# A change to a kernel

A Trainium2 kernel in raw Bass. Each change is traced through the code before it is run; then its result is given, and at the end why.

## The inputs

From the reference program:

~~~python
D_MODEL = 1024
BATCH = 1
SEQ = 512
DEPTH = 1
N_HEADS = 8
QK_NOPE_DIM = 64
QK_ROPE_DIM = 32
V_HEAD_DIM = 64
Q_LORA_RANK = 256
KV_LORA_RANK = 128
ATTN_WIDTH = N_HEADS * V_HEAD_DIM
CONV_WIDTH = 512
CONV_K = 3
N_BRANCH = 2
BRANCH_WIDTH = 512
D_FF = 2816
N_SUB = 3
ROPE_THETA = 10000.0
Q_BLOCK = 128
EPS = 1e-6
IN_COLS = Q_LORA_RANK + KV_LORA_RANK + QK_ROPE_DIM + 3 * CONV_WIDTH + N_BRANCH * D_MODEL
GRID_W = 64
CTX_LEN = 256
D_FOURIER = 256
FOURIER_GROUPS = 4
D_CONV = 256
CONV_WIDTH_2 = 31
N_NA_HEADS = 8
NA_HEAD_DIM = 64
D_NA = N_NA_HEADS * NA_HEAD_DIM
WIN_ROWS = 8
WIN_COLS = 16
QKV_START = D_FOURIER + 2 * D_CONV
KV_START = QKV_START + D_NA
D_IN = QKV_START + 3 * D_NA
D_MIX = D_FOURIER + D_CONV + D_NA
D_FF_2 = 4 * D_MODEL
N_MOD = 6
RMS_EPS = 1e-6
LN_EPS = 1e-5
_drawn_inputs = setup_inputs
def setup_inputs(seed=0):
    out = dict(first_inputs(seed))
    for name, value in second_inputs(seed + 1).items():
        if name != "x":
            out[name + "_2"] = value
    return out
def setup_inputs(seed=0):
    import zlib
    import numpy as np
    out = dict(_drawn_inputs(seed))
    spreads = {}
    factors = {'b_ada': 2.979,
     'q_a_norm': 8.0,
     'kv_a_norm': 8.0,
     'q_norm_nope': 8.0,
     'k_norm_nope': 8.0,
     'q_norm_rope': 8.0,
     'k_norm_rope': 8.0,
     'norm1_g_2': 4.511,
     'conv_dw_b_2': 30.781,
     'conv_norm_g_2': 20.909,
     'conv_norm_b_2': 49.707,
     'conv_pw_b_2': 44.007,
     'na_rpb_2': 8.0,
     'norm2_g_2': 3.664}
    for name, (base, spread) in spreads.items():
        noise = np.random.default_rng([zlib.crc32(name.encode()), seed]).standard_normal(out[name].shape)
        drawn = base * np.exp(spread * noise) if base else spread * noise
        out[name] = __import__('jax').numpy.asarray(drawn.astype(out[name].dtype))
    for name, factor in factors.items():
        out[name] = (out[name] * factor).astype(out[name].dtype)
    return out
~~~

## The kernel

This version passes the check below. Parts that the changes do not touch are left out, as marked.

~~~python
import numpy as np
import concourse.bass as bass
from concourse import mybir
from contextlib import ExitStack, contextmanager
F32 = mybir.dt.float32
F32R = mybir.dt.float32r
I32 = mybir.dt.int32
ALU = mybir.AluOpType
ACT = mybir.ActivationFunctionType
AX = mybir.AxisListType
P = 128
D = 1024
KC = D // P
S = 512
TT = S // P
CTX = 256
FF = 2816
EPS, LN_EPS = 1e-6, 1e-5
H = 8
DN, DR, DV = 64, 32, 64
DQ = DN + DR
QR, KR = 256, 128
CW, CK = 512, 3
COLS, ROWS = 64, 8
WIN = 16
QC = 16
KW = 32
NEAR = (0, QC // 2, QC // 2 + WIN, 2 * WIN)
VARIANT = (0, 1, 1, 2)
RPB_R, RPB_C = 2 * ROWS - 1, 2 * WIN - 1
SPAN = (ROWS - 1) * RPB_C + KW + WIN
BIAS_BANKS = (2, 3, 5, 6, 7, 5, 6, 7)
SPAN_IN = SPAN - SPAN % 16
CW2, CK2 = 256, 31
PAD2 = CK2 // 2
DH = 64
# ... lines 37 to 43 left out
GEM = 256
# ... lines 45 to 50 left out
U_CONV = U_LATENT + 4
# ... lines 52 to 62 left out
V_QA, V_KVA, V_DWB, V_LNG, V_LNB, V_PWB, V_CONV, V_ROWS = 48, 50, 51, 53, 55, 57, 59, 71
# ... lines 64 to 74 left out
    def add(self, k=1):
# ... lines 76 to 88 left out
def block_pair_kernel(nc, a, out):
    with ExitStack() as ctx:
# ... lines 91 to 100 left out
        X = sb("X", [P, KC * S])
        H_HI = sb("H_HI", [P, KC * S], F32R)
        H_LO = sb("H_LO", [P, KC * S], F32R)
        place[0] += 64
        COL3 = sb("COL3", [P, 2 * CK2])
        CSIL = sb("CSIL", [P, 3 * KC])
        RMS = sb("RMS", [P, 2 * TT])
        A_HI = sb("A_HI", [P, KC * S], F32R)
# ... lines 109 to 116 left out
        FLIP = sb("FLIP", [P, P])
        SUM32 = sb("SUM32", [P, 32])
        MOD = sb("MOD", [P, M_COLS])
# ... lines 120 to 122 left out
        STAT = sb("STAT", [P, 256])
        FOLDED = sb("FOLDED", [P, M_COLS * 4])
        SQ = sb("SQ", [P, 2 * S])
# ... lines 126 to 140 left out
        XV = sb("XV", [P, 4 * S], over=scratch)
# ... lines 142 to 146 left out
        V = sb("V", [P, TT * H * DV], over=where["QTOK"])
# ... lines 148 to 154 left out
        FREQ = small_sb("FREQ", [P, DR // 2])
# ... lines 156 to 167 left out
        PROB = sb("PROB", [P, 4 * S], over=where["V"] + TT * H * DV * 4)
        PT = sb("PT", [P, 4 * S], over=where["PROB"] + 4 * S * 4)
# ... lines 170 to 177 left out
        Q2 = sb("Q2", [P, 4 * S], over=scratch + 12 * 1024)
# ... lines 179 to 183 left out
        MASK = sb("MASK", [P, 3 * KW], over=scratch + 60 * 1024 + 64)
# ... lines 185 to 189 left out
        USWAP = sb("USWAP", [P, S], over=where["A_LO"] + 3 * S * 4)
# ... lines 191 to 193 left out
        ACC = sb("ACC", [P, 2 * S], over=where["A_HI"] + 6 * S * 4)
# ... lines 195 to 200 left out
        BIAS = sb("BIAS", [P, 3 * H * ROWS * KW], over=where["H_HI"])
        CSQ = sb("CSQ", [P, 2 * S], over=where["CV"])
        UC = sb("UC", [P, TT * S], over=where["SQ"])
        PT2 = sb("PT2", [P, 4 * S], over=where["H_LO"] + 4 * S * 4)
        assert where["PT2"] + 4 * S * 4 <= where["H_LO"] + KC * S * 4
        PROB2 = sb("PROB2", [P, 4 * S], over=where["SQ"])
# ... lines 207 to 216 left out
        bank = [ctx.enter_context(nc.psum_tensor(f"bank{i}", [P, S], F32)) for i in range(8)]
# ... lines 218 to 258 left out
        dve_seq = sem("dve_seq")
# ... lines 260 to 279 left out
        neg_ready = sem("neg_ready")
        exp_done = sem("exp_done")
# ... lines 282 to 332 left out
        ytok_act = sem("ytok_act")
        ytok_dve = sem("ytok_dve")
        out_done = sem("out_done")
        def chunk(t, k, n=S):
            return t[:, bass.ds(k * n, n)]
        def heads(t):
            return t.rearrange("p (h d) -> p h d", h=H)
        def soft_pair(p, i):
            return STAT[:, 160 + p % 2 * 6 + 2 * i:160 + p % 2 * 6 + 2 * i + 2]
        def by_c(t):
            return t.rearrange("p (c n) -> p c n", c=2)
        def by_part(t):
            return t.rearrange("p (c i f) -> p c i f", c=2, i=2)
        def by_residue(t):
            return t.rearrange("p (r q) -> p q r", r=TT)
        def by_token(t):
            return t.rearrange("p (q r) -> p q r", r=TT)
        def by_rows(t):
            return t.rearrange("p (r j c) -> p j r c", r=ROWS, j=TT)
        def by_tiles(t):
            return t.rearrange("p (j r c) -> p j r c", j=TT, r=ROWS)
# ... lines 354 to 396 left out
        rpb = nc.dram_tensor("rpb_padded", (2 * WIN + H * RPB_R * RPB_C,), F32, kind="Internal").ap()
# ... lines 398 to 407 left out
        def _(sp):
            def load_strip(u, slot, src):
                dst = strip_of(RAW, slot)[:, 0:src.shape[1] * src.shape[2]]
                sp.wait_ge(lo_ready, u + 1)
                sp.dma_start(dst.rearrange("p (k n) -> p k n", k=src.shape[1]), src).then_inc(raw_in[slot], 16)
            def load_gem(slot, src):
                dst = GBUF[:, slot * KC * GEM:(slot + 1) * KC * GEM].rearrange("p (k n) -> p k n", k=KC)
                sp.dma_start(dst, src).then_inc(gem_in[slot], 16)
            def load_strips(u0, count, src):
                with loop(sp, count // RING) as it:
                    for j in range(RING):
                        load_strip(it * RING + (u0 + j), (u0 + j) % RING, src(it * RING + j))
            def load_gem_after(slot, seq, src):
                sp.wait_ge(gem_done, seq - (GEM_RING - 1))
                load_gem(slot, src)
            def load_ffn(u, f, seq, w13, w2, src):
                for part, (c0, chunks) in enumerate(FFN_PARTS):
                    ups, tile_up, downs, tile_down = GEM_PLAN[f][part]
                    per = up_turn(ups, chunks)
                    def turn(it):
                        for j in range(2 * per):
                            col = (it * per + (j // 2 + c0)) * P + (j % 2) * FF
                            load_strip(it * 2 * per + (u + j), (u + j) % RING, w13[:, :, bass.ds(col, P)])
                            if ups and j % 2 and j // 2 < GEM_RING:
                                load_gem_after(j // 2, it * GEM_RING + (seq + j // 2), src(tile_up(it, j // 2)))
# ... lines 433 to 457 left out
            def load_halves(half):
                for j in range(RING):
                    src = w13[0][:, half * KC // 2:(half + 1) * KC // 2, j // 2 * P + j % 2 * FF:j // 2 * P + j % 2 * FF + P]
                    sp.dma_start(first_half(RAW, j, half).rearrange("p (k n) -> p k n", k=KC // 2),
                                 src).then_inc((first_raw, raw_in)[half][j], 16)
# ... lines 463 to 486 left out
            for name, n in (("q_norm_nope", DN), ("k_norm_nope", DN), ("q_norm_rope", DR), ("k_norm_rope", DR)):
                sp.dma_start(HEADW[:, at:at + n], a[name].to_broadcast([P, n])).then_inc(head_in, 16)
# ... lines 489 to 510 left out
            for s, col in enumerate(IN2_COLS):
                load_strip(U_IN2 + s, (U_IN2 + s) % RING, w_in2[:, :, col:col + P])
                if s == 8:
# ... lines 514 to 517 left out
                    sp.dma_start(MASK[:, :], a["near"].rearrange("p v k -> p (v k)")).then_inc(table_in, 16)
                    sp.dma_start(WF[:, :].rearrange("p (k n) -> p k n", k=2), rows_of(a["w_fourier_2"][0])).then_inc(table_in, 16)
                    sp.dma_start(PW[:, :].rearrange("p (k n) -> p k n", k=2), rows_of(a["conv_pw_w_2"][0])).then_inc(table_in, 16)
                if s == 11:
                    sp.wait_ge(rpb_in, 16 * 3)
                    sp.wait_ge(gem_done, T_2)
                    for r in range(ROWS):
                        src = bass.AP(rpb.tensor, r * RPB_C, [[1, QC], [RPB_R * RPB_C, H], [1, SPAN_IN]])
                        sp.dma_start(RPB[r * QC:(r + 1) * QC, 0:H * SPAN_IN].rearrange("p (h c) -> p h c", h=H),
                                     src).then_inc(table_in, 16)
# ... lines 528 to 538 left out
        def _(pool):
# ... lines 540 to 545 left out
            pool.affine_select(out=IDENT[:, :], in_=IDENT[:, :], compare_op=ALU.not_equal, fill=1.0, base=0,
                               pattern=[[-1, P]], channel_multiplier=1).then_inc(ident_ready, 1)
            pool.wait_ge(ident_ready, 1)
            pool.tensor_tensor(SUM32[:, :], IDENT[:, 0:32], IDENT[:, 32:64], ALU.add).then_inc(pool_seq, 1)
            for i in (2, 3):
                pool.wait_ge(pool_seq, i)
                pool.tensor_tensor(SUM32[:, :], SUM32[:, :], IDENT[:, 32 * i:32 * i + 32], ALU.add).then_inc(pool_seq, 1)
            pool.wait_ge(pool_seq, 4)
            pool.sem_inc(const_ready, 1)
            pool.memset(FLIP[:, :], 0.0).then_inc(pool_seq, 1)
            pool.wait_ge(pool_seq, 5)
            pool.affine_select(out=FLIP[:, :], in_=FLIP[:, :], compare_op=ALU.not_equal, fill=1.0, base=1 - P,
                               pattern=[[1, P]], channel_multiplier=1).then_inc(flip_ready, 1)
            sq, seq = Tally(sq_ready), Tally(pool_seq)
            seq.n = 5
            def sum_squares(clear):
                if clear:
                    pool.wait_ge(stat_ready, clear)
                pool.memset(SSUM[:, :], 0.0).then_inc(pool_seq, 1)
                pool.wait_ge(pool_seq, seq.add())
                for k in range(KC - 1):
# ... lines 567 to 577 left out
        def _(pe):
# ... lines 579 to 590 left out
            def strip(u, slot, hi, lo, chunks=KC, n=S, cols=P, each=None):
                wait_strip(u)
                for k in range(chunks):
                    if each is not None:
# ... lines 595 to 701 left out
            def attend(turn, scores, keys, prob, pt, values, meanwhile):
                pairs = TT * H // 2
                p0, n0, c0 = turn * pairs, turn * 2 * pairs, turn * H // 2
                for p in range(pairs + 3):
                    if p < pairs:
                        if p >= 2:
                            pe.wait_ge(exp_done, n0 + 2 * p - 2)
                        scores(p).then_inc(score_done, 1)
                    meanwhile(p)
                    if 0 <= p - 2 < pairs:
                        m = p - 2
                        pe.wait_ge(prob_ready, p0 + m + 1)
                        if m >= 1:
                            pe.wait_ge(pt_ready, n0 + 2 * m)
                        for i in range(2):
                            for k in range(keys(m)):
                                at = (m % 2 * 2 + i) * S + k * P
                                mm = pe.transpose(bank[4 + i][:, k * P:(k + 1) * P], prob[:, at:at + P], IDENT[:, :])
                            mm.then_inc(prob_turned, 1)
                    if p >= 3:
                        m = p - 3
                        c, j = m // TT, m % TT
                        pe.wait_ge(pt_ready, n0 + 2 * m + 2)
                        if c >= 2 and j == 0:
                            pe.wait_ge(olo_ready, c0 + c - 1)
                        for k in range(keys(m)):
                            for i in range(2):
                                at = (m % 2 * 2 + i) * S + k * P
                                mm = pe.matmul(bank[6 + c % 2][DH * i:DH * i + DH, j * P:(j + 1) * P], values(2 * c + i, j, k),
                                               pt[:, at:at + P], start=k == 0, stop=k == keys(m) - 1)
                        mm.then_inc(pv_done, 1)
                pe.wait_ge(exp_done, n0 + 2 * pairs)
                keep_warm(8, 0)
                pe.wait_ge(olo_ready, c0 + H // 2)
            def mixer1():
# ... lines 737 to 779 left out
                def scores(p):
# ... lines 781 to 818 left out
            def mixer2():
# ... lines 820 to 847 left out
                pe.wait_ge(table_in, 16 * (6 + ROWS))
# ... lines 849 to 913 left out
                def scores(p):
# ... lines 915 to 1015 left out
        def _(act):
            def split_hi(u, slot, turn):
                act.wait_ge(raw_in[slot], turn * 16 + 16)
                act.wait_ge(strip_done, u + 1)
                act.activation(strip_of(W_HI, slot), strip_of(RAW, slot), ACT.Copy).then_inc(hi_ready, 1)
# ... lines 1021 to 1026 left out
            def square(k, j):
                act.activation(SQ[:, j * S:(j + 1) * S], chunk(X, k), ACT.Square).then_inc(sq_ready, 1)
            def token_rms(b=4):
                act.wait_ge(stat_ready, std.add())
                act.activation(RMS[:, 0:TT], bank[b][:, 0:TT], ACT.Sqrt, bias=CONST[:, 0:1], scale=1.0 / D).then_inc(std_ready, 1)
            def norm(shift, between=None):
                for k in range(KC):
                    act.wait_ge(un_ready, un.add())
                    act.activation(chunk(H_HI, k), chunk(NRM, k % 4), ACT.Identity,
                                   bias=MOD[:, shift + k:shift + k + 1]).then_inc(nhi_ready, 1)
                    if between is not None and k % 2:
                        between(k // 2)
            def ffn_up(u0, chunks):
                def turn(it, u0, c0, split=0):
                    for p in range(2):
# ... lines 1042 to 1048 left out
                        act.activation(chunk(A_HI, it * 2 + (c0 + p)), HF[:, p * S:(p + 1) * S], ACT.Copy).then_inc(ahi_ready, 1)
                if u0 == U_FFN0:
                    turn(0, u0, 0, split=1)
                    with loop(act, chunks // 2 - 1) as it:
                        turn(it, u0 + RING, 2)
                else:
                    with loop(act, chunks // 2) as it:
                        turn(it, u0, 0)
            def down(u0, squares=None):
                if squares is not None:
# ... lines 1059 to 1062 left out
                            act.wait_ge(bank_free, u0 + k + RING)
                            if squares + k > 2:
                                act.wait_ge(sq_used, squares + k - 2)
                            square(k - 1, (k - 1) % 2)
                    return
                with loop(act, KC // RING) as it:
                    for j in range(RING):
                        split_next(u0, it, j)
            def attend(turn, keys, prob, pt, output, meanwhile):
                pairs = TT * H // 2
                p0, n0 = turn * pairs, turn * 2 * pairs
                for p in range(pairs + 4):
                    if 0 <= p - 2 < pairs:
                        m = p - 2
                        if m >= 2:
                            act.wait_ge(pv_done, p0 + m - 1)
                        for i in range(2):
                            act.wait_ge(prob_turned, n0 + 2 * m + i + 1)
                            act.activation(chunk(pt, m % 2 * 2 + i)[:, 0:keys(m)], bank[4 + i][:, 0:keys(m)], ACT.Copy).then_inc(pt_ready, 1)
                    if p < pairs:
                        for i in range(2):
                            act.wait_ge(neg_ready, n0 + 2 * p + i + 1)
                            act.activation(chunk(prob, p % 2 * 2 + i)[:, 0:keys(p)], bank[p % 2 * 2 + i][:, 0:keys(p)], ACT.Exp,
                                           bias=soft_pair(p, 0)[:, i:i + 1], accum_out=soft_pair(p, 1)[:, i:i + 1]).then_inc(exp_done, 1)
                    if p == 1:
                        meanwhile()
                    if p >= 7 and (p - 3) % TT == 0:
                        c = (p - 3) // TT - 1
                        act.wait_ge(pv_done, p0 + (c + 1) * TT)
                        output(c, bank[6 + c % 2][:, :]).then_inc(ohi_ready, 1)
            def mixer1():
                token_rms()
# ... lines 1095 to 1104 left out
                act.activation(UN[:, S:2 * S], bank[4][:, :], ACT.Sqrt, bias=CONST[:, 0:1], scale=1.0 / QR).then_inc(lat_std, 1)
                act.activation(RINV[:, :], bank[5][:, :], ACT.Sqrt, bias=CONST[:, 0:1], scale=1.0 / KR).then_inc(lat_std, 1)
# ... lines 1107 to 1113 left out
                for n in range(3 * TT):
                    act.wait_ge(up_done, n + 1)
                    if n < 2 * TT:
                        act.activation(chunk(QTOK, n, half), bank[4 + n % 4][:, 0:half], ACT.Copy).then_inc(up_read, 1)
                    else:
                        act.activation(heads(chunk(KTOK, n - 2 * TT, H * DQ))[:, :, 0:DN],
                                       bank[4 + n % 4][:, :].rearrange("p (h d) -> p h d", h=H), ACT.Copy).then_inc(up_read, 1)
# ... lines 1121 to 1123 left out
                with loop(act, TT, (hsum, 1)) as t:
# ... lines 1125 to 1127 left out
                    for j in range(RING):
# ... lines 1129 to 1132 left out
                        if j == 0:
                            act.wait_ge(head_sum, hsum.add())
                            act.activation(STAT[:, 0:2 * H], STAT[:, 0:2 * H], ACT.Sqrt, bias=CONST[:, 0:1],
                                           scale=1.0 / DN).then_inc(head_std, 1)
                            act.activation(STAT[:, 2 * H:3 * H + 1], STAT[:, 2 * H:3 * H + 1], ACT.Sqrt, bias=CONST[:, 0:1],
                                           scale=1.0 / DR).then_inc(head_std, 1)
                for n in range(0, 2 * H, 2):
                    act.wait_ge(turned, n + 1)
                    act.activation(chunk(QT, n // 2), bank[4 + n % 4][0:DQ, :], ACT.Copy).then_inc(turn_act, 1)
                def values():
                    for n in range(2 * H, 2 * H + TT, 2):
                        act.wait_ge(turned, n + 1)
                        act.activation(chunk(V, n - 2 * H), bank[4 + n % 4][:, :], ACT.Copy).then_inc(turn_act, 1)
                attend(0, lambda p: (p % TT + 1) * P, PROB, PT,
                       lambda c, src: act.activation(chunk(A_HI, c), src, ACT.Copy), values)
                with loop(act, KC // RING) as it:
                    for j in range(RING):
                        split_next(U_BRANCH, it, j)
                        act.wait_ge(merged, it * RING + (j + 1))
                        act.activation(chunk(H_HI, it * RING + j), UN[:, j % 2 * S:(j % 2 + 1) * S], ACT.Copy).then_inc(mhi_ready, 1)
                down(U_OUT, KC - 1)
            def mixer2():
                act.wait_ge(gem_done, T_2)
                def context_strip(s):
# ... lines 1157 to 1159 left out
                    act.activation(dst, bank[(U_CTX + s) % RING][:, 0:CTX], ACT.Copy).then_inc(bank_free, 1)
# ... lines 1161 to 1165 left out
                def turned_values(n):
                    act.wait_ge(vw_turned, n + 1)
                    act.activation(window_values(n), window_bank(n), ACT.Copy).then_inc(vw_act, 1)
                for s in range(len(IN2_COLS)):
                    u = U_IN2 + s
                    split_next(U_IN2, 0, s)
                    src = bank[u % RING]
                    if s in (2, 4):
                        act.wait_ge(strip_done, u + 1 + RING)
                        p = s // 2 - 1
                        act.activation(SQ[:, p * S:(p + 1) * S], src[:, :], ACT.Sigmoid).then_inc(sig_ready, 1)
                    if s == 6:
                        act.wait_ge(bank_free, u + RING)
                    if s >= 6:
                        act.wait_ge(strip_done, u + 1 + RING)
                        part, c = (s - 6) // 4, (s - 6) % 4
                        if part == 0:
                            ins = act.activation(by_tiles(chunk(Q2, c)), by_rows(src[:, :]), ACT.Copy, scale=DH ** -0.5)
                        elif part == 1:
                            ins = act.activation(KT2[:, c * KEYS:c * KEYS + S], src[:, :], ACT.Copy)
                        else:
                            if c >= 2:
                                act.wait_ge(vw_turned, 2 * c - 2)
                            for j in range(TT):
                                ins = act.activation(
                                    chunk(VT, c % 2 * TT + j, ROWS * KW).rearrange("p (r c) -> p r c", r=ROWS),
                                    src[:, :].rearrange("p (r c) -> p r c", r=ROWS)[:, :, NEAR[j]:NEAR[j] + KW], ACT.Copy)
                        ins.then_inc(bank_free, 1)
                        if s >= 15:
                            turned_values(2 * (s - 15))
                    if s == 13:
                        act.wait_ge(table_in, 16 * 6)
                        for i in range(2):
                            act.activation(chunk(TABLE, i).rearrange("p (r q) -> p r q", r=TT),
                                           chunk(TRAW, i).rearrange("p (q r) -> p r q", r=TT), ACT.Copy).then_inc(table_split, 1)
# ... lines 1201 to 1203 left out
                swap, src = by_part(USWAP[:, :]), by_part(bank[0][:, :])
                act.activation(swap[:, :, 0, :], src[:, :, 1, :], ACT.Copy, scale=-1.0)
                act.activation(swap[:, :, 1, :], src[:, :, 0, :], ACT.Copy).then_inc(swap_ready, 1)
                for r, b in ((0, 2), (2, 3)):
                    act.wait_ge(uc_done, b + 1)
                    act.activation(chunk(UC, r), bank[b][:, :], ACT.Copy).then_inc(uc_act, 1)
# ... lines 1210 to 1213 left out
                act.activation(LNR[:, 0:TT], bank[4][:, 0:TT], ACT.Sqrt, bias=CONST[:, 1:2], scale=1.0 / CW2).then_inc(ln_std, 1)
                act.wait_ge(ft_done, 1)
                act.activation(by_token(chunk(FT, 0)), by_residue(bank[0][:, :]), ACT.Copy).then_inc(ft_act, 1)
                for c in range(2):
                    act.wait_ge(z_ready, c + 1)
                    act.activation(chunk(ACC, c), chunk(ACC, c), ACT.Silu, bias=COL1[:, V_LNB + c:V_LNB + c + 1],
                                   scale=COL1[:, V_LNG + c:V_LNG + c + 1]).then_inc(act_ready, 1)
                def outputs():
                    for i, m in enumerate((2, 3, 0, 1)):
                        act.wait_ge(mix_done, i + 1)
                        if m < 2:
                            ins = act.activation(chunk(A_HI, m), bank[4 + i][:, :], ACT.Copy)
                        else:
                            ins = act.activation(chunk(A_HI, m), bank[4 + i][:, :], ACT.Identity,
                                                 bias=COL1[:, V_PWB + m - 2:V_PWB + m - 1])
                        ins.then_inc(mix_hi, 1)
                attend(1, lambda p: S, PROB2, PT2,
                       lambda c, src: act.activation(by_rows(chunk(A_HI, 4 + c)), by_tiles(src), ACT.Copy), outputs)
                down(U_OUT2, 3 * (KC - 1))
            def mlp():
                token_rms()
                norm(M_2 + 3 * KC)
                for part in range(MLP_PARTS):
                    u = U_MLP + 2 * KC * part
                    with loop(act, KC // RING) as it:
                        for j in range(RING):
# ... lines 1240 to 1244 left out
                            act.activation(chunk(A_HI, it * RING + j), HF[:, j % 2 * S:(j % 2 + 1) * S],
                                           ACT.Copy).then_inc(ahi_ready, 1)
# ... lines 1247 to 1254 left out
            def copy_x(n):
                act.wait_ge(x_turned, n + 1)
                act.activation(chunk(X, X_ORDER[n]), bank[X_ORDER[n]][:, :], ACT.Copy).then_inc(x_act, 1)
            def first_rows(k):
# ... lines 1259 to 1261 left out
                act.activation(GROW[:, k % 2 * GEM:(k % 2 + 1) * GEM], bank[6 + k % 2][:, 0:GEM], ACT.Copy).then_inc(grow_ready, 1)
            def first_halves(half, slots=range(RING)):
                for j in slots:
                    act.wait_ge((first_raw, raw_in)[half][j], 16)
                    act.activation(first_half(W_HI, j, half), first_half(RAW, j, half),
                                   ACT.Copy).then_inc((first_hi, hi_ready)[half], 1)
            for t in range(TT):
                act.wait_ge(x_in[t], 16)
                act.activation(SQ[:, :], XTOK[:, t * D:(t + 1) * D], ACT.Square, accum_out=STAT[:, 208 + t:209 + t]).then_inc(xsq_done, 1)
                act.wait_ge(xsq_done, t + 1)
            copy_x(X_ACT[0])
            act.activation(RMS[:, 0:TT], STAT[:, 208:208 + TT], ACT.Sqrt, bias=CONST[:, 0:1], scale=1.0 / D).then_inc(std_ready, 1)
# ... lines 1274 to 1283 left out
            for k in range(KC):
                act.wait_ge(un_ready, un.add())
                act.activation(chunk(H_HI, k), chunk(NRM, k % 4), ACT.Identity, bias=MOD[:, k:k + 1]).then_inc(nhi_ready, 1)
# ... lines 1287 to 1297 left out
            for i, (_, chunks) in enumerate(FFN_PARTS):
                ffn_up(u, chunks)
                u += 2 * chunks
                if i == 1:
                    act.wait_ge(ctx_in, 16)
                    for t in range(2):
                        act.activation(SQ[:, :], CTOK[:, t * D:(t + 1) * D], ACT.Square,
                                       accum_out=STAT[:, 200 + t:201 + t]).then_inc(ctx_sq, 1)
                        act.wait_ge(ctx_sq, t + 1)
                    act.activation(STAT[:, 200:202], STAT[:, 200:202], ACT.Sqrt, bias=CONST[:, 0:1],
                                   scale=1.0 / D).then_inc(ctx_std, 1)
                down(u, 2 * (KC - 1) if i == 2 else None)
                u += KC
                if i == 1:
                    for k in range(KC):
                        act.wait_ge(ctx_full, k + 1)
                        act.activation(chunk(C_HI, k, CTX), chunk(HF, k % 4, CTX), ACT.Copy).then_inc(chi_ready, 1)
# ... lines 1315 to 1318 left out
            for t in range(TT):
                act.wait_ge(y_turned, t + 1)
                act.activation(YTOK[:, t * D:t * D + S], bank[4 + t][:, :], ACT.Copy,
                               scale=RMS[:, TT + t:TT + t + 1]).then_inc(ytok_act, 1)
        @block.vector
        def _(dve):
            seq = Tally(dve_seq)
            def after(ins):
                ins.then_inc(dve_seq, 1)
                dve.wait_ge(dve_seq, seq.add())
            def split_lo(u, slot):
                dve.wait_ge(hi_ready, u + 1)
                dve.tensor_tensor(strip_of(W_LO, slot), strip_of(RAW, slot), strip_of(W_HI, slot).bitcast(F32),
                                  ALU.subtract).then_inc(lo_ready, 1)
# ... lines 1333 to 1347 left out
            def gem_tile(slot, vec, at):
                g = GBUF[:, slot * KC * GEM:(slot + 1) * KC * GEM]
                acc = GACC[:, 0:GEM], GACC[:, GEM:]
                for k in range(KC):
                    if k < 2:
                        ins = dve.tensor_scalar(acc[k], g[:, k * GEM:(k + 1) * GEM], CSIL[:, vec + k:vec + k + 1], None, ALU.mult)
                    else:
                        dve.wait_ge(dve_seq, seq.add(0) - 1)
                        ins = dve.scalar_tensor_tensor(out=acc[k % 2], in0=g[:, k * GEM:(k + 1) * GEM],
                                                       scalar=CSIL[:, vec + k:vec + k + 1], in1=acc[k % 2],
                                                       op0=ALU.mult, op1=ALU.add)
                    ins.then_inc(dve_seq, 1)
                    seq.add()
                dve.wait_ge(dve_seq, seq.add(0))
# ... lines 1362 to 1373 left out
            def mod_columns(c0, c1, bias):
                summed[0] += 1
                dve.wait_ge(mod_summed, summed[0])
                after(dve.tensor_tensor(MOD[:, c0:c1], bank[5][:, c0:c1], COL2[:, bias:bias + c1 - c0], ALU.add))
            def factors(dst, scale, weight):
                return dve.scalar_tensor_tensor(out=AMOD[:, dst:dst + KC], in0=MOD[:, scale:scale + KC], scalar=1.0,
# ... lines 1380 to 1385 left out
            def norm(factor, shift, between=None):
                dve.wait_ge(rinv_ready, rinv.add())
                start = h_own.n
                def normed(k):
                    if k >= 4:
                        dve.wait_ge(h_ready, start + k - 3)
                    dve.scalar_tensor_tensor(out=chunk(NRM, k % 4), in0=chunk(X, k), scalar=AMOD[:, factor + k:factor + k + 1],
# ... lines 1393 to 1395 left out
                for k in range(KC):
                    dve.wait_ge(nhi_ready, nhi.add())
                    dve.scalar_tensor_tensor(out=chunk(H_LO, k), in0=chunk(NRM, k % 4), scalar=MOD[:, shift + k:shift + k + 1],
                                             in1=chunk(H_HI, k).bitcast(F32), op0=ALU.add, op1=ALU.subtract).then_inc(h_ready, 1)
# ... lines 1400 to 1402 left out
                    if between is not None and k % 2:
                        between(k // 2)
            def ffn_up(u0, chunks, ups, seq_no, vec, tile, also):
                gem, per = [], up_turn(ups, chunks)
                if ups:
                    gem = [(t, 16) for t in gem_of] + [(seq, 4 * gem_seq + (2 * (gem_seq + 1) if also is not None else 0))]
                def turn(it, skip=False):
                    for c in range(per):
# ... lines 1411 to 1421 left out
                        dve.tensor_tensor(chunk(A_LO, it * per + c), HF[:, p * S:(p + 1) * S],
                                          chunk(A_HI, it * per + c).bitcast(F32), ALU.subtract).then_inc(alo_ready, 1)
                        if ups and c < GEM_RING:
                            gem_step(c, it * GEM_RING + (seq_no + c), vec, tile(it, c), also if c % 2 else None)
                if u0 == U_FFN0:
                    turn(0, skip=True)
                    for it in range(1, chunks // per):
                        turn(it)
                else:
                    with loop(dve, chunks // per, (silu, per), (ahi, per), (alo_own, per), *gem) as it:
                        turn(it)
            def down(u0, gate, gate0, seq_no=0, vec=None, tile=None, gem_at=()):
                def turn(it, strips):
                    for j in strips:
                        split_next(u0, it, j)
                        dve.wait_ge(strip_done, it * RING + (u0 + j + 1 + RING))
                        dve.scalar_tensor_tensor(out=chunk(X, it * RING + j), in0=bank[(u0 + j) % RING][:, :],
                                                 scalar=gate[:, bass.ds(it * RING + (gate0 + j), 1)],
                                                 in1=chunk(X, it * RING + j), op0=ALU.mult, op1=ALU.add).then_inc(bank_free, 1)
                        if u0 + KC == STRIPS:
                            dve.wait_ge(bank_free, u0 + j + 1 + RING)
                            dve.tensor_scalar(chunk(YT, j), chunk(X, j), COL1[:, V_FIN + j:V_FIN + j + 1], None,
# ... lines 1444 to 1447 left out
                if gem_at or u0 + KC == STRIPS:
                    turn(0, range(KC))
                else:
                    with loop(dve, KC // RING) as it:
                        turn(it, range(RING))
            def ffn(u, f, seq_no, vec, gate0, also, after_up, after_down):
                for part, (_, chunks) in enumerate(FFN_PARTS):
                    ups, tile_up, downs, tile_down = GEM_PLAN[f][part]
                    ffn_up(u, chunks, ups, seq_no, vec, tile_up, also)
                    after_up[part]()
                    u, seq_no = u + 2 * chunks, seq_no + ups
# ... lines 1459 to 1477 stand in the diff
                        m = p - 1
                        dve.wait_ge(exp_done, n0 + 2 * m + 2)
                        after(dve.reciprocal(soft_pair(m, 2), soft_pair(m, 1)))
                        for i in range(2):
                            probs = chunk(prob, m % 2 * 2 + i)[:, 0:keys(m)]
                            ins = dve.tensor_scalar(probs, probs, soft_pair(m, 2)[:, i:i + 1], None, ALU.mult)
                        ins.then_inc(prob_ready, 1)
                    if p == 1:
                        meanwhile()
                    if p >= 7 and (p - 3) % TT == 0:
                        c = (p - 3) // TT - 1
                        dve.wait_ge(ohi_ready, c0 + c + 1)
                        output(c, bank[6 + c % 2][:, :]).then_inc(olo_ready, 1)
            def mixer1():
# ... lines 1492 to 1499 left out
                for j in range(4):
                    ins = dve.memset(ub[j][:, 0:CK - 1], 0.0)
                after(ins)
# ... lines 1503 to 1517 left out
                for j in range(4):
                    split_next(U_CONV + 4, 0, j)
                    dve.wait_ge(strip_done, U_CONV + 4 + j + 1 + RING)
                    ins = dve.tensor_tensor(ub[j][:, CK - 1:], bank[(U_CONV + j) % RING][:, :], chunk(XV, j), ALU.mult)
                    ins.then_inc(bank_free, 1)
# ... lines 1523 to 1531 left out
                after(dve.tensor_copy(STAT[:, 100:100 + TT], POS[:, :]))
                for t in range(TT):
                    ins = dve.tensor_scalar(ang[:, t * DR // 2:(t + 1) * DR // 2], FREQ[:, :], STAT[:, 100 + t:101 + t], None, ALU.mult)
                after(ins)
                for i, (quarter, add) in enumerate(((0.0, 0.0), (0.25, np.pi / 2))):
                    r = ANGLE[:, (i + 1) * n:(i + 2) * n]
                    after(dve.tensor_scalar(tmp, ang, 1 / (2 * np.pi), quarter, ALU.mult, ALU.add))
                    after(dve.tensor_scalar(tmp, tmp, ROUND, ROUND, ALU.add, ALU.subtract))
                    src = ang
                    for part in TURN:
                        after(dve.scalar_tensor_tensor(out=r, in0=tmp, scalar=-part, in1=src, op0=ALU.mult, op1=ALU.add))
                        src = r
# ... lines 1544 to 1546 left out
                for j in range(4):
# ... lines 1548 to 1552 left out
                    dve.tensor_tensor(chunk(A_LO, 4 + j), chunk(XV, j), chunk(A_HI, 4 + j).bitcast(F32),
                                      ALU.subtract).then_inc(mixed, 1)
# ... lines 1555 to 1560 left out
                def over_heads(ap, heads=H):
                    return ap.unsqueeze(1).to_broadcast([P, heads, ap.shape[1]])
                def over_features(ap, n):
                    return ap.unsqueeze(2).to_broadcast([P, ap.shape[1], n])
# ... lines 1565 to 1578 left out
                with loop(dve, TT, (seq, 14), (hsq, 3), (hstd, 2)) as t:
# ... lines 1580 to 1586 left out
                    dve.tensor_reduce(STAT[:, 3 * H:3 * H + 1], TQ1[:, H * DN:H * DN + DR], AX.X, ALU.add).then_inc(head_sum, 1)
# ... lines 1588 to 1594 left out
                    scaled(k[:, :, 0:DN], STAT[:, 32 + H:32 + 2 * H], wk)
                    scaled(kr, STAT[:, 32 + 3 * H:32 + 3 * H + 1], wkr)
                    rotated(kr, t, UN[:, 800:])
                    after(dve.tensor_copy(k[:, :, DN:], kr.to_broadcast([P, H, DR])))
# ... lines 1599 to 1607 left out
                attend(0, lambda p: (p % TT + 1) * P, None, PROB,
                       lambda c, src: dve.tensor_tensor(chunk(A_LO, c), src, chunk(A_HI, c).bitcast(F32), ALU.subtract), values)
                with loop(dve, KC // RING, (seq, 2 * RING)) as it:
                    for j in range(RING):
# ... lines 1612 to 1619 left out
                        dve.tensor_tensor(chunk(H_LO, it * RING + j), un, chunk(H_HI, it * RING + j).bitcast(F32),
                                          ALU.subtract).then_inc(mlo_ready, 1)
                down(U_OUT, MOD, 40)
            def mixer2():
# ... lines 1624 to 1629 left out
                for c in range(2):
                    dve.memset(cv[c][:, 0:PAD2], 0.0)
                    ins = dve.memset(cv[c][:, PAD2 + S:], 0.0)
                after(ins)
                taps = [(c, t) for c in range(2) for t in range(CK2)]
                def convolve(count):
                    for c, t in taps[:count]:
                        tap, v = COL3[:, 2 * t + c:2 * t + c + 1], cv[c][:, t:t + S]
                        if t == 0:
                            ins = dve.tensor_scalar(chunk(ACC, c), v, tap, COL1[:, V_DWB + c:V_DWB + c + 1], ALU.mult, ALU.add)
                        else:
                            ins = dve.scalar_tensor_tensor(out=chunk(ACC, c), in0=v, scalar=tap, in1=chunk(ACC, c),
                                                           op0=ALU.mult, op1=ALU.add)
                        after(ins)
# ... lines 1644 to 1649 left out
                for s in range(len(IN2_COLS)):
                    u = U_IN2 + s
                    split_next(U_IN2, 0, s)
                    if s < 2:
                        dve.wait_ge(strip_done, u + 1 + RING)
                        dve.tensor_copy(chunk(UT, s), bank[u % RING][:, :]).then_inc(bank_free, 1)
                        if s == 1:
# ... lines 1657 to 1660 left out
                            dve.tensor_tensor(mix[:, :, S // 2:], lower, upper, ALU.subtract)
                            dve.tensor_tensor(mix[:, :, 0:P], half[:, :, 0:P], half[:, :, P:], ALU.add)
                            after(dve.tensor_tensor(mix[:, :, P:2 * P], half[:, :, 0:P], half[:, :, P:], ALU.subtract))
                            dve.sem_inc(ut_mixed, 1)
                    elif s in (3, 5):
# ... lines 1666 to 1668 left out
                        ins = dve.tensor_tensor(cv[c][:, PAD2:PAD2 + S], bank[u % RING][:, :], SQ[:, c * S:(c + 1) * S], ALU.mult)
                        ins.then_inc(bank_free, 2)
# ... lines 1671 to 1675 left out
                def biases(heads):
                    for h in heads:
                        dve.wait_ge(rpb_turned, h + 1)
                        span = bank[BIAS_BANKS[h]][:, 0:SPAN]
                        for v in range(3):
                            first = WIN - v * WIN // 2
                            ins = dve.tensor_tensor(chunk(BIAS, v * H + h, ROWS * KW).rearrange("p (k c) -> p k c", k=ROWS),
                                                    bass.AP(span.tensor, span.offset + first, [span.ap[0], [RPB_C, ROWS], [1, KW]]),
                                                    MASK[:, v * KW:(v + 1) * KW].unsqueeze(1).to_broadcast([P, ROWS, KW]), ALU.add)
                        ins.then_inc(bias_ready, 1)
                biases(range(2))
                for n in (7, 9):
                    turned_values(n)
                dve.wait_ge(uc_done, 2)
                dve.wait_ge(swap_ready, 1)
                for r, op in ((1, ALU.add), (3, ALU.subtract)):
                    dve.tensor_tensor(chunk(UC, r), bank[1][:, :], USWAP[:, :], op).then_inc(uc_dve, 1)
# ... lines 1693 to 1706 left out
                def outputs():
                    for i, m in enumerate((2, 3, 0, 1)):
                        dve.wait_ge(mix_hi, i + 1)
                        lo, hi = chunk(A_LO, m), chunk(A_HI, m).bitcast(F32)
                        if m < 2:
                            ins = dve.tensor_tensor(lo, bank[4 + i][:, :], hi, ALU.subtract)
                        else:
                            ins = dve.scalar_tensor_tensor(out=lo, in0=bank[4 + i][:, :], scalar=COL1[:, V_PWB + m - 2:V_PWB + m - 1],
                                                           in1=hi, op0=ALU.add, op1=ALU.subtract)
# ... lines 1716 to 1723 stand in the diff
                down(U_OUT2, MOD, M_2 + 2 * KC)
            def mlp():
                token_factors()
                norm(A_2 + KC, M_2 + 3 * KC)
                for part in range(MLP_PARTS):
                    u = U_MLP + 2 * KC * part
                    with loop(dve, KC // RING, (silu, RING), (ahi, RING), (alo_own, RING)) as it:
                        for j in range(RING):
# ... lines 1732 to 1739 left out
                            dve.tensor_tensor(chunk(A_LO, it * RING + j), hf, chunk(A_HI, it * RING + j).bitcast(F32),
                                              ALU.subtract).then_inc(alo_ready, 1)
# ... lines 1742 to 1758 left out
            def context_rms():
                dve.wait_ge(ctx_std, 1)
                after(dve.reciprocal(STAT[:, 204:206], STAT[:, 200:202]))
                for j in range(2):
                    dve.tensor_scalar(CTOK[:, j * D:(j + 1) * D], CTOK[:, j * D:(j + 1) * D], STAT[:, 204 + j:205 + j], None,
                                      ALU.mult).then_inc(ctx_ready, 1)
            def context():
# ... lines 1766 to 1768 left out
                for k in range(KC + 1):
# ... lines 1770 to 1776 left out
                    if k >= 1:
                        dve.wait_ge(chi_ready, k)
                        dve.tensor_tensor(chunk(C_LO, k - 1, CTX), chunk(HF, (k - 1) % 4, CTX),
                                          chunk(C_HI, k - 1, CTX).bitcast(F32), ALU.subtract).then_inc(clo_ready, 1)
# ... lines 1781 to 1783 left out
            def copy_x(n):
                dve.wait_ge(x_turned, n + 1)
                dve.tensor_copy(chunk(X, X_ORDER[n]), bank[X_ORDER[n]][:, :]).then_inc(x_dve, 1)
# ... lines 1787 to 1792 left out
            for dst, at in ((COL1[:, 0:V_ROWS], 16), (COL2[:, :], 128), (COL3[:, :], 256)):
                ins = dve.tensor_copy(dst, bank[5][:, at:at + dst.shape[1]])
            ins.then_inc(cols_ready, 1)
# ... lines 1796 to 1798 left out
            def first_halves(half, slots=range(RING)):
                for j in slots:
                    dve.wait_ge((first_hi, hi_ready)[half], j + 1)
                    dve.tensor_tensor(first_half(W_LO, j, half), first_half(RAW, j, half), first_half(W_HI, j, half).bitcast(F32),
                                      ALU.subtract).then_inc((first_lo, lo_ready)[half], 1)
            for k in range(KC):
# ... lines 1805 to 1817 left out
                dve.scalar_tensor_tensor(out=chunk(H_LO, k), in0=chunk(NRM, k % 4), scalar=MOD[:, k:k + 1],
                                         in1=chunk(H_HI, k).bitcast(F32), op0=ALU.add, op1=ALU.subtract).then_inc(h_ready, 1)
# ... lines 1820 to 1840 left out
def constants():
    f = 1.0 / np.float32(10000) ** (np.arange(0, DR, 2, dtype=np.float32) / np.float32(DR))
    feat = np.arange(DH)
    turn = 2 * np.pi * np.outer(feat, feat) / DH
    two = np.kron(np.eye(2), np.cos(turn)), np.kron(np.eye(2), np.sin(turn))
    tok = np.arange(S)
    turn = 2 * np.pi * (np.outer(tok, tok) % S) / S
    scale = 1.0 / np.sqrt(S * DH)
    q, k = np.arange(P)[:, None], np.arange(P)[None, :]
    near = np.zeros((P, 3, KW), np.float32)
# ... lines 1851 to 1874 left out
~~~

## The check

Each version is built for the chip and then run in the instruction-level simulator with its race detector on. The run must end, and the outputs must be finite and agree with the reference within bounds. A version can fail by a data race, a semaphore race, a deadlock, NaN or inf, wrong values, a read of memory that it has not written, or a refusal by the build. The simulator fills memory that was never written with NaN and refuses most reads of bytes that still belong to an earlier tile.

## Change 1, to the kernel above

~~~diff
--- before.py
+++ after.py
@@ -1459,19 +1459,21 @@
                     down(u, GHALF, gate0, seq_no, vec, tile_down, GEM_AFTER if downs else ())
                     after_down[part]()
                     u, seq_no = u + KC, seq_no + downs
-            def attend(turn, keys, masked, prob, output, meanwhile):
+            def attend(turn, keys, biased, prob, output, meanwhile):
                 pairs = TT * H // 2
                 p0, n0, c0 = turn * pairs, turn * 2 * pairs, turn * H // 2
                 for p in range(pairs + 4):
                     if p < pairs:
                         dve.wait_ge(score_done, p0 + p + 1)
-                        if masked is not None:
+                        if biased is not None:
                             for i in range(2):
-                                masked(p, i, bank[p % 2 * 2 + i]).then_inc(dve_seq, 1)
+                                dve.tensor_reduce(soft_pair(p, 3)[:, i:i + 1], bank[p % 2 * 2 + i][:, ROWS * KW:keys(p)], AX.X, ALU.min).then_inc(dve_seq, 1)
                                 seq.add()
                         for i in range(2):
-                            if masked is not None:
+                            if biased is not None:
                                 dve.wait_ge(dve_seq, seq.add(0) - 1 + i)
+                                biased(p, i, bank[p % 2 * 2 + i]).then_inc(neg_ready, 1)
+                                continue
                             dve.tensor_reduce(soft_pair(p, 0)[:, i:i + 1], bank[p % 2 * 2 + i][:, 0:keys(p)], AX.X, ALU.max,
                                               negate=True).then_inc(neg_ready, 1)
                     if 0 <= p - 1 < pairs:
@@ -1716,8 +1718,9 @@
                         ins.then_inc(mixed, 1)
                 def biased(p, i, scores):
                     c, j = p // TT, p % TT
-                    return dve.tensor_tensor(scores[:, 0:ROWS * KW], scores[:, 0:ROWS * KW],
-                                             chunk(BIAS, VARIANT[j] * H + 2 * c + i, ROWS * KW), ALU.add)
+                    return dve.tensor_tensor_reduce(scores[:, 0:ROWS * KW], scores[:, 0:ROWS * KW],
+                                                    chunk(BIAS, VARIANT[j] * H + 2 * c + i, ROWS * KW), 1.0, soft_pair(p, 3)[:, i:i + 1],
+                                                    ALU.subtract, ALU.max, soft_pair(p, 0)[:, i:i + 1])
                 attend(1, lambda p: S, biased, PROB2,
                        lambda c, src: dve.tensor_tensor(by_rows(chunk(A_LO, 4 + c)), by_tiles(src),
                                                         by_rows(chunk(A_HI, 4 + c).bitcast(F32)), ALU.subtract), outputs)
~~~

### Trace

**Step 1. The hunks.**
- Hunk 1, signature: `masked` becomes `biased` in the vector engine's `attend`. Turn 0 still passes `None`.
- Hunk 1, first inner loop: the in-place bias add becomes `tensor_reduce(soft_pair(p, 3)..., bank[p % 2 * 2 + i][:, ROWS * KW:keys(p)], AX.X, ALU.min)`. It touches `STAT`, banks 0 to 3 and `dve_seq`.
- Hunk 1, second inner loop: for turn 1, `biased(...)` now increments `neg_ready` and `continue` skips the negated maximum.
- Hunk 2: `biased` becomes `tensor_tensor_reduce` over columns 0:256 with `BIAS`, factor 1.0, start value `soft_pair(p, 3)`, `ALU.subtract`, `ALU.max`, result in `soft_pair(p, 0)`.

**Step 2. Semaphore counts.** Per pair, the old turn 1 put 2 increments on `dve_seq` and 2 on `neg_ready` in the two inner loops of the hunk. The new one does the same: two minimum reduces on `dve_seq`, two combined operations on `neg_ready`. For p = 0, after both reduces the tally is n. The wait is n - 1 for i = 0 and n for i = 1, so each combined operation waits for the reduce that made its start value. ACT waits `neg_ready` at `n0 + 2 * p + i + 1`, which is 1 and 2 past n0 for p = 0, and 31 and 32 for p = 15. Every value is reached. In turn 0 the `biased is not None` tests fail and the old negated reduce runs. No deadlock comes from these counts.

**Step 3. Operands and bounds.** `ROWS * KW` is 8 × 32 = 256, and turn 1 passes `lambda p: S`, so the reduce reads columns 256:512 of a 512-column bank. The combined operation has one PSUM tensor input (scores) and one SBUF tensor input (`BIAS`). The Trainium skill's PSUM page allows at most one PSUM tensor input to a VectorE instruction, and this has one. The output is fp32 into PSUM, which that page permits. The [P, 1] operands are fp32. Whether the builder accepts this operator pair is not shown by the printed lines, and the Trainium skill does not say. `BIAS` index: `VARIANT[j] * H + 2 * c + i` is at most 2·8 + 6 + 1 = 23 of 24 chunks, so it stays inside.

**Step 4. Where does `soft_pair(p, 3)` lie?** The helper is `STAT[:, 160 + p % 2 * 6 + 2 * i : ... + 2]`, with a stride of 6 between parities and room for indices 0, 1 and 2.
- p = 0: index 0 is 160:162, index 1 is 162:164, index 2 is 164:166, index 3 is 166:168.
- p = 1: index 0 is 166:168, index 3 is 172:174.

So index 3 of an even pair is index 0 of the odd pair. Is the odd pair's index 0 still in use when the next even pair writes index 3? ACT reads it as the bias of `ACT.Exp` for p = 1. At p = 2 the vector engine waits `score_done` at p0 + 3. TensorE issues `scores(2)` after `exp_done` reaches n0 + 2·2 - 2 = n0 + 2, which covers the exponentials of p = 0 only. The vector engine's previous iteration, p = 1, handled m = 0 and waited `exp_done` at n0 + 2, again p = 0 only. No printed wait in this loop orders Exp of p = 1 (n0 + 3, n0 + 4) before the reduce of p = 2 writes 166:168. `outputs` is called once at p = 1. A middle trip, p = 8, needs no such call: score 8 follows exp_done n0 + 14 and the vector engine has waited n0 + 14, both covering pair 6, while Exp of pair 7 reads 166:168. That is an unordered write against a read. The last even trip, p = 14, is alike.

**Step 5. What value reaches the exponential?** Before the change, banks held `scores + BIAS` in columns 0:256, and `soft_pair(p, 0)` held the negated maximum from `negate=True`. ACT computes `ACT.Exp` with `bias=soft_pair(p, 0)[:, i:i + 1]` and no `scale`, thus exp(x + bias). After the change, the bank holds `scores - BIAS`. Has anything else turned a sign to match? Q2 is still written with `scale=DH ** -0.5`, positive. `biases` still adds span and `MASK` with `ALU.add`. The Exp line is not in the diff. So the bias enters with the wrong sign.

**Step 6. How large is the wrong sign?** `BIAS` includes `MASK`, whose lines past `near = np.zeros((P, 3, KW), np.float32)` are left out. Since the passing version adds it to scores before a softmax, excluded columns must carry a strongly negative number, say -M. A query uses a window of 16 columns out of the 32 kept, so excluded columns are expected in a row. Subtracting gives s + M there. The running maximum is then about M, and `soft_pair(p, 0)` receives +M instead of a negated maximum. ACT evaluates exp(s + M + M), which is exp(2M). Fp32 exponentials overflow above about 88, so any M above roughly 45 gives inf. The exact M is not printed, but a mask much weaker than that would hardly suppress keys.

**Step 7. First trip by hand, p = 0.** The reduce stores the least context score in 166:168. The combined operation writes `scores - BIAS` to bank 0 and about +M to column 160. `neg_ready` reaches n0 + 1, ACT's Exp writes inf into `PROB2` and inf through `accum_out` into 162. At p = 1 the vector engine takes `reciprocal(soft_pair(0, 2), soft_pair(0, 1))`, giving 0, and the following `tensor_scalar` multiplies inf by 0, giving NaN. This would happen even if ACT's sum were examined only later. TensorE then transposes `PROB2` with an identity matmul and uses it in the value product, so the NaN spreads through `A_HI` to the output.

**Step 8. Softmax shift as a rescue?** A softmax is unchanged by any common shift, so the positive maximum alone could be harmless for small scores. It does not rescue this case: the subtracted mask makes the excluded keys dominant, and if M were small the weights would be finite and wrong.

**Step 9. Neighbours.** The minimum reduce reads columns that nothing rewrites, and the combined operation follows `score_done` on the same bank. ACT's Exp follows `neg_ready`, which the combined operation carries at its own completion. Reuse of the bank is guarded by `exp_done` in TensorE's loop. These close.

**Step 10. Weighing.** Two faults stand. The sign fault strikes at pair 0 on every schedule, producing inf and, at the vector engine's p = 1 trip, NaN. The overlap of `soft_pair(even, 3)` with `soft_pair(odd, 0)` is an unordered access from pair 2 on, later in the run, and may be reported instead if the detector speaks first. Finite wrong values remain only for a weak mask. The forecast is a failure by inf or NaN, with the data race as the main alternative.

Verdict before the run: it produces NaN or inf (chance of passing: 3 in 100).

### Result

The version produced NaN or inf.

~~~text
NonfiniteError: dt.float32@bank0_set:[[512, 128], [1, 512]]_acted has 65536 nonfinite elements, 100%
~~~

## Trying a fix

Steps 5 to 7 found it: subtracting BIAS and returning a positive maximum make Exp of bank0 infinite, all 65536 elements. Negated Q2, ALU.min and an Exp scale of -1.0 restore the sign. Step 4's overlap needs a free slot: soft_pair(p, 1) serves until Exp overwrites it.

~~~diff
--- before.py
+++ after.py
@@ -1084,5 +1084,6 @@
                             act.wait_ge(neg_ready, n0 + 2 * p + i + 1)
                             act.activation(chunk(prob, p % 2 * 2 + i)[:, 0:keys(p)], bank[p % 2 * 2 + i][:, 0:keys(p)], ACT.Exp,
-                                           bias=soft_pair(p, 0)[:, i:i + 1], accum_out=soft_pair(p, 1)[:, i:i + 1]).then_inc(exp_done, 1)
+                                           bias=soft_pair(p, 0)[:, i:i + 1], scale=-1.0 if turn else 1.0,
+                                           accum_out=soft_pair(p, 1)[:, i:i + 1]).then_inc(exp_done, 1)
                     if p == 1:
                         meanwhile()
@@ -1181,5 +1182,5 @@
                         part, c = (s - 6) // 4, (s - 6) % 4
                         if part == 0:
-                            ins = act.activation(by_tiles(chunk(Q2, c)), by_rows(src[:, :]), ACT.Copy, scale=DH ** -0.5)
+                            ins = act.activation(by_tiles(chunk(Q2, c)), by_rows(src[:, :]), ACT.Copy, scale=-(DH ** -0.5))
                         elif part == 1:
                             ins = act.activation(KT2[:, c * KEYS:c * KEYS + S], src[:, :], ACT.Copy)
@@ -1468,5 +1469,5 @@
                         if biased is not None:
                             for i in range(2):
-                                dve.tensor_reduce(soft_pair(p, 3)[:, i:i + 1], bank[p % 2 * 2 + i][:, ROWS * KW:keys(p)], AX.X, ALU.min).then_inc(dve_seq, 1)
+                                dve.tensor_reduce(soft_pair(p, 1)[:, i:i + 1], bank[p % 2 * 2 + i][:, ROWS * KW:keys(p)], AX.X, ALU.min).then_inc(dve_seq, 1)
                                 seq.add()
                         for i in range(2):
@@ -1720,6 +1721,6 @@
                     c, j = p // TT, p % TT
                     return dve.tensor_tensor_reduce(scores[:, 0:ROWS * KW], scores[:, 0:ROWS * KW],
-                                                    chunk(BIAS, VARIANT[j] * H + 2 * c + i, ROWS * KW), 1.0, soft_pair(p, 3)[:, i:i + 1],
-                                                    ALU.subtract, ALU.max, soft_pair(p, 0)[:, i:i + 1])
+                                                    chunk(BIAS, VARIANT[j] * H + 2 * c + i, ROWS * KW), 1.0, soft_pair(p, 1)[:, i:i + 1],
+                                                    ALU.subtract, ALU.min, soft_pair(p, 0)[:, i:i + 1])
                 attend(1, lambda p: S, biased, PROB2,
                        lambda c, src: dve.tensor_tensor(by_rows(chunk(A_LO, 4 + c)), by_tiles(src),
~~~

With Q2 negated, the bank holds -(scores + BIAS), the minimum is the negated maximum, and Exp with scale -1.0 gives the old probabilities. Column use stays within 160:172; the old reciprocal has finished before the slot is reused, and neg_ready orders ACT's overwrite. No count changes. The risks are a left-out use of Q2 that needs its positive sign, and a builder that refuses ALU.min in this operation; both look small. Chance of passing: 85 in 100.

The patched version was refused by the build.

~~~text
AssertionError: tensor_tensor_reduce: (op0=subtract, op1=min) has no custom-DVE op; supported combos are [('add', 'add'), ('add', 'max'), ('add', 'min'), ('mult', 'add'), ('mult', 'max'), ('subtract', 'max')]
  line 1831, in _: mixer2()
  line 1725, in mixer2: attend(1, lambda p: S, biased, PROB2,
  line 1476, in attend: biased(p, i, bank[p % 2 * 2 + i]).then_inc(neg_ready, 1)
  line 1722, in biased: return dve.tensor_tensor_reduce(scores[:, 0:ROWS * KW], scores[:, 0:ROWS * KW],
~~~

### A second try, on top of the first

The first try kept the right sign but fell short: the build refuses its operator pair before any value is computed, so the cause in steps 5 to 7 is not yet tested. The message lists the supported pairs; `subtract` goes only with `max`, and `min` only with `add`. With Q2 negated the bank holds -s, and Exp needs the bias -max(s + b), which is the minimum of -s - b. That minimum is reachable as (`add`, `min`) if BIAS itself holds -b. A maximum would need another negation per pair. The repair therefore stores -(span + MASK) in `biases`, by one `scalar_tensor_tensor` that multiplies the span by -1.0 and subtracts MASK, and `biased` adds it. The printed lines read BIAS only in `biased`, so no other reader needs the old sign.

~~~diff
--- before.py
+++ after.py
@@ -1683,7 +1683,9 @@
                         for v in range(3):
                             first = WIN - v * WIN // 2
-                            ins = dve.tensor_tensor(chunk(BIAS, v * H + h, ROWS * KW).rearrange("p (k c) -> p k c", k=ROWS),
-                                                    bass.AP(span.tensor, span.offset + first, [span.ap[0], [RPB_C, ROWS], [1, KW]]),
-                                                    MASK[:, v * KW:(v + 1) * KW].unsqueeze(1).to_broadcast([P, ROWS, KW]), ALU.add)
+                            ins = dve.scalar_tensor_tensor(
+                                out=chunk(BIAS, v * H + h, ROWS * KW).rearrange("p (k c) -> p k c", k=ROWS),
+                                in0=bass.AP(span.tensor, span.offset + first, [span.ap[0], [RPB_C, ROWS], [1, KW]]), scalar=-1.0,
+                                in1=MASK[:, v * KW:(v + 1) * KW].unsqueeze(1).to_broadcast([P, ROWS, KW]),
+                                op0=ALU.mult, op1=ALU.subtract)
                         ins.then_inc(bias_ready, 1)
                 biases(range(2))
@@ -1722,5 +1724,5 @@
                     return dve.tensor_tensor_reduce(scores[:, 0:ROWS * KW], scores[:, 0:ROWS * KW],
                                                     chunk(BIAS, VARIANT[j] * H + 2 * c + i, ROWS * KW), 1.0, soft_pair(p, 1)[:, i:i + 1],
-                                                    ALU.subtract, ALU.min, soft_pair(p, 0)[:, i:i + 1])
+                                                    ALU.add, ALU.min, soft_pair(p, 0)[:, i:i + 1])
                 attend(1, lambda p: S, biased, PROB2,
                        lambda c, src: dve.tensor_tensor(by_rows(chunk(A_LO, 4 + c)), by_tiles(src),
~~~

The pair (`add`, `min`) stands in the list of the message. The bank becomes -s - b, the minimum starts from the least negated context score, and Exp with scale -1.0 returns exp(s + b - max). Semaphores and bytes of `biases` stay as they were. Remaining risks are a builder limit on three-dimensional operands of `scalar_tensor_tensor`, a left-out reader of Q2 or BIAS, and a race that the earlier stops hid. Chance of passing: 86 in 100.

The patched version passed the check.

The pass confirms that the negated form builds and gives values within bounds without a reported race. It is a cure and adds no wait. The one-pass bias and minimum are kept. Moving the start value to `soft_pair(p, 1)` was not run alone, so the run does not prove that this hunk was needed. Both tries rest on left-out lines: the readers of `Q2` are not printed, and only the pass speaks for them. The patched version was not run on a chip.

## Why change 1 failed

The deciding rule is on the Trainium skill's ScalarE page: ACTIVATE computes func(scale * in + bias), so a softmax shift must arrive already negated. Before the change, `negate=True` in the reduce supplied that sign, and `ALU.add` kept `MASK` suppressing keys. The mask's constants are not printed; an overflow in all 65536 elements, context columns included, fits strongly negative ones. On a chip the same arithmetic overflows (not run).

The trace in hindsight. The forecast was right. Steps 5 to 7 decided it, with step 6 resting on unprinted `MASK` values.

Step 4 is false at two trips. For p = 2, "No printed wait in this loop orders" overlooks the `outputs` call inside the loop: its `dve.wait_ge(mix_hi, i + 1)` waits for what ACT increments after Exp of pair 1. For p = 8, `ohi_ready` c0 + 1, awaited at p = 7, follows Exp of pair 7.

Step 10's "from pair 2 on" is false: on the printed lines the overlap is first unordered at p = 4, then at 6, 10 and 14. The runs did not settle that race. The patched version lacks it, because the start value stays in its own pair's columns, which `neg_ready` hands over to Exp.

To carry over. When a softmax maximum is fused into the bias step, follow the sign of score, bias, mask and maximum together into func(scale * in + bias), and check that the build supports the operator pair. For a helper indexed past its old count, check its stride as well.
